# A change to a kernel

A Trainium2 kernel in raw Bass for eight cores. Each change is traced through the code before it is run; then its result is given, and at the end why.

## The inputs

From the reference program:

~~~python
D_MODEL = 1024
BATCH = 1
SEQ = 1024
DEPTH = 1
HEAD_DIM = 64
N_HEADS_A = 8
N_HEADS_B = 8
N_KV_B = 2
GQA_GROUP = N_HEADS_B // N_KV_B
D_A = N_HEADS_A * HEAD_DIM
D_B = N_HEADS_B * HEAD_DIM
D_KV_B = N_KV_B * HEAD_DIM
D_MIX = D_A + D_B
SPLITS = (D_A, 2 * D_A, 3 * D_A, 4 * D_A, 4 * D_A + D_B, 4 * D_A + D_B + D_KV_B, 4 * D_A + D_B + 2 * D_KV_B)
D_IN = 4 * D_A + 2 * D_B + 2 * D_KV_B
DIL_PATTERNS = ((128, 1), (512, 4), (2048, 16))
BLOCK = 128
GRID_W = 64
ROPE_THETA = 10000.0
N_BUCKETS = 32
MAX_DISTANCE = 1024
PLE_DIM = 256
EPS = 1e-6
NEG_INF = -1e30
kernel_name = "hybrid_dilated_gqa2drope_encoder_layer"
_drawn_inputs = setup_inputs
def setup_inputs(seed: int = 0) -> dict:
    key = jax.random.key(seed)
    ks = jax.random.split(key, 13)
    f32 = jnp.float32
    x = jax.random.normal(ks[0], (BATCH, SEQ, D_MODEL), f32)
    p = jax.random.normal(ks[1], (DEPTH, BATCH, SEQ, PLE_DIM), f32)
    ln_g = 1.0 + 0.02 * jax.random.normal(ks[2], (DEPTH, D_MODEL), f32)
    w_in = jax.random.normal(ks[3], (DEPTH, D_MODEL, D_IN), f32) * D_MODEL ** -0.5
    qn_a = 1.0 + 0.02 * jax.random.normal(ks[4], (DEPTH, HEAD_DIM), f32)
    kn_a = 1.0 + 0.02 * jax.random.normal(ks[5], (DEPTH, HEAD_DIM), f32)
    qn_b = 1.0 + 0.02 * jax.random.normal(ks[6], (DEPTH, HEAD_DIM), f32)
    kn_b = 1.0 + 0.02 * jax.random.normal(ks[7], (DEPTH, HEAD_DIM), f32)
    w_out = jax.random.normal(ks[8], (DEPTH, D_MIX, D_MODEL), f32) * D_MIX ** -0.5
    w_ple = jax.random.normal(ks[9], (DEPTH, PLE_DIM, D_MODEL), f32) * PLE_DIM ** -0.5
    w_pgate = jax.random.normal(ks[10], (DEPTH, D_MODEL, D_MODEL), f32) * D_MODEL ** -0.5
    rel_bias = 0.5 * jax.random.normal(ks[11], (N_BUCKETS, N_HEADS_A), f32)
    return {"x": x, "p": p, "ln_g": ln_g, "w_in": w_in, "qn_a": qn_a, "kn_a": kn_a,
            "qn_b": qn_b, "kn_b": kn_b, "w_out": w_out, "w_ple": w_ple,
            "w_pgate": w_pgate, "rel_bias": rel_bias}
def setup_inputs(seed=0):
    import zlib
    import numpy as np
    out = dict(_drawn_inputs(seed))
    spreads = {}
    factors = {'ln_g': 8.0,
     'qn_a': 8.0,
     'kn_a': 8.0,
     'qn_b': 8.0,
     'kn_b': 8.0,
     'rel_bias': 2.916,
     'p': 3.567,
     'w_ple': 3.582,
     'w_pgate': 5.101}
    for name, (base, spread) in spreads.items():
        noise = np.random.default_rng([zlib.crc32(name.encode()), seed]).standard_normal(out[name].shape)
        drawn = base * np.exp(spread * noise) if base else spread * noise
        out[name] = __import__('jax').numpy.asarray(drawn.astype(out[name].dtype))
    for name, factor in factors.items():
        out[name] = (out[name] * factor).astype(out[name].dtype)
    return out
~~~

## The kernel

This version passes the check below. Parts that the changes do not touch are left out, as marked.

~~~python
import math
from contextlib import ExitStack
import concourse.bass as bass
import numpy as np
from concourse import mybir
F32 = mybir.dt.float32
F32R = mybir.dt.float32r
ACT = mybir.ActivationFunctionType
ALU = mybir.AluOpType
AX = mybir.AxisListType
CORES = 8
P = 128
SEQ = 1024
D_MODEL = 1024
KT = D_MODEL // P
MT = SEQ // P
HD = 64
NA = NB = 8
NKV = 2
# ... lines 20 to 26 left out
KEYS_A = 2 * OWN + (RES - 1) * WIN
TILES_A = -(-KEYS_A // P)
LAST_A = KEYS_A - (TILES_A - 1) * P
PAD_A = TILES_A * P
# ... lines 31 to 34 left out
LAST_M = TILES_A - 1
TILE_ORDER = (LAST_M,) + tuple(range(LAST_M))
assert OWN == P and KEYS_A == 688 and TILES_A == 6 and LAST_A <= HD
# ... lines 38 to 46 left out
SLICES = []
for k in range(KT + 1):
    if k < KT:
        SLICES += [("in", k, KA, 512, TILES_A * (k == KT - 1))]
# ... lines 51 to 53 left out
def kvb(k):
    return ("in", k, KVB, 256, MT // 2 * (k == KT - 1))
# ... lines 56 to 58 left out
for step in range(KT):
# ... lines 60 to 67 left out
S_VA = len(SLICES)
SLICES += [("in", k, VA, 512, TILES_A * (k == KT - 1)) for k in range(KT)]
V_LAST = 3
STEPS += [range(S_VA + k, S_VA + k + 1) for k in range(KT - V_LAST)]
S_OUT = len(SLICES)
# ... lines 73 to 82 left out
assert S_OUT > LO_RING and (LO_RING - HI_RING) % 2 == 0
LO_CELLS = LO_RING + PAIRS - RING_PAIRS
ACC1, ACC2, ACC3 = 0, 8, 14
ACC_OUT = 20
LATE = 30
def in_pair(n):
    return S_OUT - LO_RING + 2 * n + 1 if n < LO_ONLY else S_OUT - RING_PAIRS + n
def lo_cell(s):
    if s < S_OUT:
        return s % LO_RING
    n = (s - S_OUT) % PAIRS
    return in_pair(n) % LO_RING if n < RING_PAIRS else LO_RING + n - RING_PAIRS
def by_pool(s):
    return S_OUT <= s < S_OUT + PAIRS or SLICES[s][0] == "in" and SLICES[s][2] == KVB
EARLY = 10
SPLIT_AT = {1: 10, 2: 11, 3: 12, 4: 13, 5: 14, 6: 15, 7: 16, 9: 17, 10: 18, 11: 19, 12: 20}
assert sorted(SPLIT_AT.values()) == list(range(EARLY, PAIRS))
def split_count(s):
# ... lines 101 to 108 stand in the diff
def stream_pieces():
    pieces = [("x", 0, -KT, KT + 512), ("w", 0, KA, 512), ("x", 0, 512, 512)]
    for s in range(1, S_OUT):
        _, k, c0, n, _ = SLICES[s]
        if s < S_GATES and c0 == KA:
            pieces.append(("x", k, 0, SEQ))
        pieces.append(("w", s, c0, n))
    return pieces
def stream_place(what, index, c0):
    at = 0
# ... lines 119 to 122 left out
def hybrid_layer(nc, stream, x_rows, pT, w_out, w_ple, w_pgate, rel_bias,
                 gains_c, ident_c, onehot_c, mask_c, cs_c, out):
    ctx = ExitStack()
    with ctx:
        def alloc(stack, name, shape, dt=F32):
            return stack.enter_context(nc.sbuf_tensor(name, shape, dt))
        def sem(name):
            return ctx.enter_context(nc.semaphore(name))
# ... lines 131 to 138 left out
        QBH = alloc(ctx, "QB_high", [P, NKV, NB // 2, P], F32R)
        QBL = alloc(ctx, "QB_low", [P, NKV, NB // 2, P], F32R)
        gates = alloc(ctx, "gates", [P, D_MODEL])
        x_n2 = alloc(ctx, "x_rows2", [P, D_MODEL])
        small = alloc(ctx, "small", [P, 256])
# ... lines 144 to 153 left out
        with ExitStack() as st:
            KTB = alloc(st, "KTB", [P, NKV, SEQ], F32R)
# ... lines 156 to 162 left out
        with ExitStack() as st:
            VB = alloc(st, "VB", [P, MT, NKV, 2 * HD], F32R)
# ... lines 165 to 175 left out
        with ExitStack() as st:
            alloc(st, "raw_0", [P, 8, 512])
            rawKB = alloc(st, "rawKB", [P, MT, NKV, HD])
# ... lines 179 to 181 left out
        with ExitStack() as st:
            VAT = alloc(st, "VA", [P, TILES_A, NA, 2 * HD], F32R)
        alloc(ctx, "place4", [P, TILES_A * NA * 2 * HD])
# ... lines 185 to 193 left out
        with ExitStack() as st:
            tab_k = alloc(st, "tab_k", [P, 4, MT, HD // 2])
# ... lines 196 to 199 left out
        cs = alloc(ctx, "cos_sin", [P, 2, MT, HD // 2])
# ... lines 201 to 203 left out
            hT = alloc(st, "hT", [P, KT, 2 * SEQ + HD], F32R)
        with ExitStack() as st:
            yT = alloc(st, "yT", [P, 2, KT, P], F32R)
            PT = alloc(st, "PT", [P, 2, MT, 2, P], F32R)
            U = alloc(st, "U", [P, BIASES, KEYS_A])
            ynat = alloc(st, "ynat", [P, D_MODEL])
            ysum = alloc(st, "y_sum", [P, 2, 4 * HD])
            with ExitStack() as inner:
                late_ht_in = alloc(inner, "late_ht_loaded", [P, HT_PAIRS, 2, 512])
            late_ht = alloc(st, "late_ht", [P, HT_PAIRS, 2, 512], F32R)
# ... lines 214 to 219 stand in the diff
        rstd = small[:, 26:26 + MT + 1]
        ones = small[:, 35:36]
        negmax = small[:, 40:56]
        den = small[:, 56:72]
        rden = small[:, 72:88]
        ss = small[:, 96:160].rearrange("p (i h) -> p i h", h=8)
        ssk = small[:, 160:176].rearrange("p (m h) -> p m h", h=NKV)
        relb = small[0:N_BUCKETS, 176:184]
        ps = ctx.enter_context(nc.psum_tensor("ps", [P, 8, 512], F32))
        gain_set = sem("gain_set")
        ident_in = sem("ident_in")
        warm_set = sem("warm_set")
        bias_in = sem("bias_in")
        tables_in = sem("tables_in")
        x_in = [sem(f"x_in{k}") for k in range(KT)]
        xn_in = [sem(f"xn_in{i}") for i in range(ROW_BUFFERS)]
        xn_sq = sem("xn_sq")
        x_first = [sem(f"x_first{i}") for i in range(2)]
        relb_split, onehot_set = sem("relb_split"), sem("onehot_set")
        x_hi, x_lo = sem("x_hi"), sem("x_lo")
        w_in_s = [sem(f"w_in_s{i}") for i in range(LO_CELLS)]
        w_hi, w_lo_pool, w_lo_dve = sem("w_hi"), sem("w_lo_pool"), sem("w_lo_dve")
        w_used, acc_ready = sem("w_used"), sem("acc_ready")
        strip_mm, strip_add, strip_out = sem("strip_mm"), sem("strip_add"), sem("strip_out")
        u_in = [sem(f"u_in{i}") for i in range(BIASES)]
        dve, pool = sem("dve"), sem("pool")
        ones_set = sem("ones_set")
        stat_sum = sem("stat_sum")
        x_root, rstd_ready = sem("x_root"), sem("rstd_ready")
        raw_act, raw_dve = sem("raw_act"), sem("raw_dve")
        item_sq, item_red, item_root, item_norm = sem("item_sq"), sem("item_red"), sem("item_root"), sem("item_norm")
# ... lines 251 to 257 stand in the diff
        s_ready, max_done, exp_done = sem("s_ready"), sem("max_done"), sem("exp_done")
        t_ready, pt_hi, pv_done = sem("t_ready"), sem("pt_hi"), sem("pv_done")
        pt_lo = sem("pt_lo")
        den_inv, gate_div, y_read, y_done = sem("den_inv"), sem("gate_div"), sem("y_read"), sem("y_done")
        yt_ready, yt_hi, yt_lo = sem("yt_ready"), sem("yt_hi"), sem("yt_lo")
        own_in, p_in, p_split = sem("own_in"), sem("p_in"), sem("p_split")
        xn_add, xn_t, xn_hi, xn_lo = sem("xn_add"), sem("xn_t"), sem("xn_hi"), sem("xn_lo")
        gate_ready = sem("gate_ready")
        sig_done, out_calc, out_dma = sem("sig_done"), sem("out_calc"), sem("out_dma")
# ... lines 267 to 273 left out
        def high(s):
            n, w = (s - S_OUT) % PAIRS, SLICES[s][3]
            if s < S_OUT:
# ... lines 277 to 282 left out
        def low(s):
            n, w = (s - S_OUT) % PAIRS, SLICES[s][3]
            if s < S_OUT or n < RING_PAIRS:
                return lo_ring[:, lo_cell(s), 0:w]
            return (late_ht, late_kb, late_vb)[late_place(n)][:, n - (IN_HT, IN_KB, IN_VB)[late_place(n)], 1, 0:w]
        def loaded(s):
            n, w = (s - S_OUT) % PAIRS, SLICES[s][3]
            if s < S_OUT or n < RING_PAIRS:
                return lo_ring_in[:, lo_cell(s), 0:w]
            return (late_ht_in, late_kb_in, late_vb_in)[late_place(n)][:, n - (IN_HT, IN_KB, IN_VB)[late_place(n)], 1, 0:w]
        def wait_used(eng, s):
            if SLICES[s][4]:
                eng.wait_ge(acc_ready, sum(q[4] for q in SLICES[:s + 1]))
# ... lines 296 to 299 left out
        def high_free(eng, s):
            if HI_RING <= s < S_OUT:
                wait_used(eng, s - HI_RING)
        def low_free(eng, s):
            n = s - S_OUT
# ... lines 305 to 309 left out
            elif n < IN_KB:
                eng.wait_ge(acc_ready, ACC_OUT)
# ... lines 312 to 321 left out
        def strip_bank(b):
            return ps[0:NA, 7 - b % 2, :]
        def item_bank(j):
            return ps[:, 7 - j % 2, :]
        def item_rows(i):
            return slice(0, HD if i == LAST_M else P)
        def stat_of(m):
            return slice(MT, MT + 1) if m == LAST_M else slice(m, m + 1)
        def item_sum_at(step):
            return SUM_STEP.index(step) if step in SUM_STEP else None
        def item_at(step):
            return ITEM_STEPS.index(step) if step in ITEM_STEPS else None
        def by_act(slices):
            return [s for s in slices if not by_pool(s)]
        def slices_of(step):
            if step < KT - 3:
                return by_act(STEPS[step + 2])
# ... lines 339 to 345 stand in the diff
            if i < TILES_A:
                n = P if i != TILES_A - 1 else LAST_A
                return [(bank[ROWS[g], :].rearrange("p (j n) -> p j n", n=P)[:, :, 0:n],
                         KTA[ROWS[g], g, :, i * P:i * P + n]) for g in range(2)]
            if i < 8:
                high = QAH if i == 6 else QBH
                return [(bank[ROWS[g], :].rearrange("p (j n) -> p j n", n=P), high[ROWS[r], g])
                        for g in range(2) for r in (g, 1 - g)]
            return [(bank[ROWS[g], :], KTB[ROWS[g], g, 512 * (i - 8):512 * (i - 8) + 512]) for g in range(NKV)]
        def item_lows(j):
            i = ITEM_ORDER[j]
            if i < TILES_A:
                return [(src, high, KTA[ROWS[1 - g], g, :, i * P:i * P + src.shape[2]])
                        for g, (src, high) in enumerate(item_highs(j))]
            if i < 8:
                low = QAL if i == 6 else QBL
                return [(src, high, low[ROWS[g], g]) for g, (src, high) in enumerate(item_highs(j)[::2])]
            return [(src, high, KTB[ROWS[1 - g], g, 512 * (i - 8):512 * (i - 8) + 512])
                    for g, (src, high) in enumerate(item_highs(j))]
# ... lines 365 to 371 left out
        def tiles_of(u):
            return TILES_A if u >= NB else MT
# ... lines 374 to 382 left out
        def s_banks(u):
            b = 6 if u % 2 == 0 else 0
            return ps[:, b:b + 2, :].rearrange("p b n -> p (b n)")
        def t_tiles(u, b):
            return range(4 * b, min(4 * b + 4, tiles_of(u)))
        def pt_place(u, b, part):
            n = len(t_tiles(u, b))
            return (ps[:, 2 + b, 0:n * P].rearrange("p (t q) -> p t q", q=P), PT[:, u % 2, 4 * b:4 * b + n, part, :])
        def y_bank(g):
            return ps[:, 4 + g % 2, :].rearrange("p (i d) -> p i d", d=2 * HD)
        def y_cols(g):
            c0 = D_MODEL // 2 + 256 * g if g < 2 else 256 * (g - 2)
            return slice(c0, c0 + 256)
        YT_PARTS = (((4, 5, 6, 7), 2), ((0, 1), 3), ((2, 3), 4))
        YT_BANKS = (6, 6, 1)
        OUT_BANKS = (7, 0)
        def yt_place(n, part):
# ... lines 400 to 406 stand in the diff
        def out_cols(n):
            c, c0, c1, _ = PARTS[n]
            return slice(512 * c + c0, 512 * c + c1)
        block = ctx.enter_context(nc.Block())
        @block.sync
        def _(sp):
            def piece(what, index, c0):
                at, n = stream_place(what, index, c0)
                return stream[at:at + P * n].rearrange("(p n) -> p n", n=n)
# ... lines 416 to 423 left out
            for s in range(S_GATES):
                _, k, c0, _, _ = SLICES[s]
                if s == 0:
# ... lines 427 to 431 left out
                    continue
# ... lines 433 to 437 left out
            for dst, src, arrived in constants:
                sp.dma_start(dst, src).then_inc(arrived, 16)
            for s in range(STEPS[1].stop, S_OUT + 2):
# ... lines 441 to 443 left out
            for s in range(S_OUT + 2, S_OUT + 8):
                load_slice(s)
            sp.wait_ge(kb_norm, 1)
# ... lines 447 to 457 left out
            for s in range(S_OUT + 8, S_OUT + IN_KB):
# ... lines 459 to 463 left out
            for s in range(S_OUT + IN_KB, S_OUT + IN_VB):
                load_slice(s)
            load_bias(BIASES)
            for s in range(S_OUT + IN_VB, S_OUT + PAIRS):
# ... lines 468 to 470 left out
            for s in range(S_OUT + PAIRS, NS):
                load_slice(s)
            for n in range(len(PARTS)):
                sp.wait_ge(out_calc, n + 1)
                sp.dma_start(out[:, out_cols(n)], ofin[:, out_cols(n)]).then_inc(out_dma, 16)
            sp.wait_ge(out_dma, 16 * len(PARTS))
        @block.gpsimd
        def _(gp):
            n = [0]
            def link(ins):
                n[0] += 1
                ins.then_inc(pool, 1)
                gp.wait_ge(pool, n[0])
            gp.memset(msx, 1.0)
            gp.memset(ones, 1.0).then_inc(ones_set, 1)
            def zero_pad(j):
                if j < 2:
                    gp.wait_ge(t_ready, 2 * (NB - 2 + j) + 2)
                gp.memset(probs[:, j * PAD_A + KEYS_A:(j + 1) * PAD_A], 0.0).then_inc(pad_zero, 1)
            def split_slice(s):
                slice_in(gp, s)
                high_free(gp, s)
                link(gp.tensor_copy(high(s), loaded(s)))
                gp.tensor_tensor(low(s), loaded(s), high(s).bitcast(F32), ALU.subtract).then_inc(w_lo_pool, 1)
            def divide_gate(g):
                gt = gates[:, y_cols(g)].rearrange("p (i d) -> p i d", d=HD)
                gp.wait_ge(den_inv, g + 1)
                gp.wait_ge(gate_silu, 1)
                gp.tensor_tensor(gt, gt, rden[:, 4 * g:4 * g + 4].unsqueeze(2).broadcast_to([P, 4, HD]), ALU.mult)\
                    .then_inc(gate_div, 1)
            def gate_heads(g):
                gp.wait_ge(y_read, g + 1)
                gp.wait_ge(gate_div, g + 1)
                gp.tensor_tensor(ynat[:, y_cols(g)], ysum[:, g % 2, :], gates[:, y_cols(g)], ALU.mult)\
                    .then_inc(y_done, 1)
            def split_p():
                gp.wait_ge(p_in, 16)
                link(gp.tensor_copy(pTr[:, 0], pTs[:, :, :]))
                gp.tensor_tensor(pTr[:, 1], pTs[:, :, :], pTr[:, 0].bitcast(F32), ALU.subtract).then_inc(p_split, 1)
            for s in range(S_GATES, S_VA):
                if s == STEPS[2].stop:
                    gp.wait_ge(bias_in, 48)
# ... lines 513 to 519 stand in the diff
                if u == NB - 1:
                    zero_pad(0)
                if u % 4 == 1 and u >= 5:
                    gate_heads(u // 4 - 1)
                if u == NB - 1:
                    zero_pad(1)
                if u % 4 == 3 and u < UNITS - 1:
                    divide_gate(u // 4)
                if u == 0:
                    zero_pad(2)
                if u == 8:
                    split_p()
                if u in SPLIT_AT:
                    split_slice(S_OUT + SPLIT_AT[u])
# ... lines 534 to 536 left out
        def _(act):
            def hi_slice(s):
                slice_in(act, s)
                high_free(act, s)
                act.activation(high(s), loaded(s), ACT.Copy).then_inc(w_hi, 1)
# ... lines 542 to 550 left out
            act.wait_ge(ones_set, 1)
            act.activation(small[:, 36:37], ones, ACT.Sqrt)
            for s in range(S_GATES):
                _, k, col, _, _ = SLICES[s]
                if s == 0:
                    for c in range(2):
                        c0, c1 = 512 * c, 512 * c + 512
                        act.wait_ge(x_first[c], 16)
                        act.activation(x_part(0, 0, c0, c1), x_raw(0, c0, c1), ACT.Copy, scale=x_raw(0, -KT, 1 - KT))\
# ... lines 560 to 562 left out
                    continue
                if col == KA:
                    act.wait_ge(gain_set, 1)
                    act.wait_ge(x_in[k], 16)
                    act.activation(x_part(0, k, 0, SEQ), x_raw(k, 0, SEQ), ACT.Copy, scale=gT[:, k:k + 1])\
# ... lines 568 to 576 left out
            for m in range(0, 8, 2):
                act.wait_ge(acc_ready, ACC1 + m + 1)
                act.activation(raw[:, m, :], ps[:, m, :], ACT.Copy).then_inc(raw_act, 1)
# ... lines 580 to 586 left out
            def item_rooted(j):
                i = ITEM_ORDER[j]
                rows = item_rows(i)
                act.wait_ge(item_red, j + 1)
                act.wait_ge(stat_sum, 3 if 4 <= i < TILES_A else 2 if 1 <= i < 4 else 1)
                act.activation(ss[rows, i, :], ss[rows, i, :], ACT.Sqrt,
                               bias=eps64[rows, stat_of(i if i < TILES_A else 0)]).then_inc(item_root, 1)
            def item_high(j):
                act.wait_ge(item_t, j + 1)
                if j == 8:
                    act.wait_ge(strip_out, 16)
                for src, dst in item_highs(j):
                    ins = act.activation(dst, src, ACT.Copy)
# ... lines 600 to 616 stand in the diff
                    act.activation(gates[:, 512 * c:512 * c + 512], ps[:, 4 + c, :], ACT.Copy,
                                   scale=rstd[:, 0:1]).then_inc(gate_done, 1)
            def kb_square():
                act.wait_ge(kb_raw, MT // 2)
                act.wait_ge(item_norm, ITEM_ORDER.index(7) + 1)
                act.activation(rope_tmp[:, :, :].rearrange("p t n -> p (t n)"),
                               rawKB[:, :, :, :].rearrange("p m h d -> p (m h d)"), ACT.Square).then_inc(kb_sq, 1)
            for step in range(2 * KT):
                if step < KT and item_sum_at(step - 1) is not None:
                    item_rooted(item_sum_at(step - 1))
                if step == 6:
# ... lines 628 to 639 stand in the diff
                    item_squares(item_sum_at(step + 1))
                for s in slices_of(step):
                    hi_slice(s)
                if item_at(step) is not None and step != KT - 1:
                    item_high(item_at(step))
                for m in SQUARES.get(step, ()):
                    square_rows(m)
                for m in SQUARES.get(step, ()):
                    if m + ROW_BUFFERS < MT:
                        load_rows(m + ROW_BUFFERS)
                if step == KT:
                    kb_square()
# ... lines 652 to 660 stand in the diff
                rows, src = slice(0, P), ps[:, m, :]
                if m == LAST_M:
                    act.activation(va_end[:, :], ps[HD:, m, :], ACT.Copy).then_inc(va_end_out, 1)
                    act.wait_ge(va_end_sum, 1)
                    rows, src = slice(0, HD), va_end[:, :]
                act.activation(VAT[rows, m, :, 0:HD], src.rearrange("p (h d) -> p h d", d=HD), ACT.Copy,
                               scale=rstd[rows, stat_of(m)]).then_inc(va_hi, 1)
            def exp(u):
                dilated = unit(u)[0]
                act.wait_ge(max_done, u + 1)
# ... lines 671 to 673 left out
                src = e if dilated else s_banks(u)
                act.activation(e, src, ACT.Exp, bias=negmax[:, u:u + 1], scale=-1.0, accum_out=den[:, u:u + 1])\
                    .then_inc(exp_done, 1)
            def pt_high(u, b):
                act.wait_ge(t_ready, 2 * u + b + 1)
                if u >= 2 and b == 0:
                    act.wait_ge(pv_done, u - 1)
                src, dst = pt_place(u, b, 0)
                act.activation(dst, src, ACT.Copy).then_inc(pt_hi, 1)
            def yt_high(n):
                act.wait_ge(yt_ready, n + 1)
# ... lines 685 to 691 stand in the diff
                    pt_high(0, 0)
                    pt_high(0, 1)
                va_high(m)
            for u in range(UNITS):
                if u == UNITS - 3:
                    yt_high(0)
                for b in range(2 if u else 0):
                    pt_high(u, b)
                if u + 2 < UNITS:
                    exp(u + 2)
            yt_high(1)
            for q in range(PAIRS, LATE):
                if q == PAIRS + 3:
                    yt_high(2)
                hi_slice(S_OUT + q)
            for c in range(2):
                act.wait_ge(xn_t, c + 1)
                act.activation(xnT[:, 0, 4 * c:4 * c + 4, :], ps[:, 2 + c, :].rearrange("p (j n) -> p j n", n=P),
                               ACT.Copy).then_inc(xn_hi, 1)
            for q in range(LATE, NS - S_OUT):
                hi_slice(S_OUT + q)
            for n in range(len(PARTS)):
# ... lines 714 to 716 left out
        def _(dv):
# ... lines 718 to 729 left out
            def tables():
# ... lines 731 to 734 left out
                for t, (tab, odd) in enumerate(((0, 0), (1, 1), (1, 0), (0, 1))):
                    dv.tensor_tensor(tab_q[:, t], cs[:, tab, 0], gains[:, 2, odd::2], ALU.mult)
                    ins = dv.tensor_tensor(tab_k[:, t], cs[:, tab],
                                           gains[:, 3, odd::2].unsqueeze(1).broadcast_to([P, MT, HD // 2]),
# ... lines 739 to 767 left out
            for m in range(1, 8, 2):
                dv.wait_ge(acc_ready, ACC1 + m + 1)
                if m == LAST_M:
                    link(dv.tensor_copy(raw[0:HD, m, :], ps[HD:, m, :]))
                    dv.tensor_tensor(raw[0:HD, m, :], ps[0:HD, m, :], raw[0:HD, m, :], ALU.add).then_inc(raw_dve, 1)
                elif m < 7:
                    dv.tensor_copy(raw[:, m, :], ps[:, m, :]).then_inc(raw_dve, 1)
                else:
                    dv.tensor_copy(raw[:, m, :].rearrange("p (j g d) -> p g j d", g=NKV, d=HD),
                                   ps[:, m, :].rearrange("p (g j d) -> p g j d", g=NKV, d=HD)).then_inc(raw_dve, 1)
# ... lines 778 to 784 left out
            def item_sums(j):
                i = ITEM_ORDER[j]
                dv.wait_ge(item_sq, j + 1)
                rows = item_rows(i)
                dv.tensor_reduce(ss[rows, i, :], sq[rows, j % 2, :].rearrange("p (h d) -> p h d", d=HD), AX.X, ALU.add)\
                    .then_inc(item_red, 1)
# ... lines 791 to 808 left out
            def item_low(j):
                dv.wait_ge(item_hi, j + 1)
                for src, high, dst in item_lows(j):
                    ins = dv.tensor_tensor(dst, src, high.bitcast(F32), ALU.subtract)
                ins.then_inc(item_lo, 1)
            def strip_sum(b):
                n0, n1 = 512 * b, min(512 * b + 512, STRIP)
                dv.wait_ge(strip_mm, b + 1)
                dv.tensor_tensor(strip_s[:, n0:n1], strip_bank(b)[:, 0:n1 - n0], strip_s[:, n0:n1], ALU.add)\
                    .then_inc(strip_add, 1)
            def row_stats(c0, c1):
                dv.wait_ge(xn_sq, min(c1, MT))
                if c1 > MT:
# ... lines 822 to 831 stand in the diff
            def dense_key_sums():
                dv.wait_ge(kb_sq, 1)
                kb2 = rope_tmp[:, :, :].rearrange("p t n -> p (t n)").rearrange("p (i d) -> p i d", d=HD)
                link(dv.tensor_reduce(ssk.rearrange("p m h -> p (m h)"), kb2, AX.X, ALU.add))
                dv.tensor_tensor(ssk, ssk, eps64[:, 0:MT].unsqueeze(2).broadcast_to([P, MT, NKV]), ALU.add)\
                    .then_inc(kb_sum, 1)
            def dense_keys():
                kb = rawKB[:, :, :, :].rearrange("p m h d -> p (m h) d")
                dv.wait_ge(kb_root, 1)
                link(dv.reciprocal(ssk, ssk))
                link(dv.tensor_tensor(kb, kb, ssk.rearrange("p m h -> p (m h)").unsqueeze(2)
                                      .broadcast_to([P, MT * NKV, HD]), ALU.mult))
                tmp = rope_tmp[:, :, :].rearrange("p t (m h d) -> p t m h d", h=NKV, d=HD // 2)
                rope(rawKB[:, :, :, 0::2], rawKB[:, :, :, 1::2],
                     lambda t: tab_k[:, t].unsqueeze(2).broadcast_to([P, MT, NKV, HD // 2]),
                     tmp[:, 0], tmp[:, 1]).then_inc(kb_norm, 1)
            for step in range(2 * KT):
                if step < KT and item_sum_at(step - 1) is not None:
# ... lines 850 to 879 stand in the diff
                    dense_key_sums()
                if step == KT + 1:
                    dense_keys()
            def va_low(i):
                m = TILE_ORDER[i]
                rows, src = slice(0, P), ps[:, m, :]
                if m == LAST_M:
                    dv.wait_ge(va_end_out, 1)
                    dv.tensor_tensor(va_end[:, :], ps[0:HD, m, :], va_end[:, :], ALU.add).then_inc(va_end_sum, 1)
                    rows, src = slice(0, HD), va_end[:, :]
                dv.wait_ge(va_hi, i + 1)
                dv.scalar_tensor_tensor(out=VAT[rows, m, :, HD:], in0=src.rearrange("p (h d) -> p h d", d=HD),
                                        scalar=rstd[rows, stat_of(m)], in1=VAT[rows, m, :, 0:HD].bitcast(F32),
                                        op0=ALU.mult, op1=ALU.subtract).then_inc(va_lo, 1)
            def largest(u):
# ... lines 895 to 903 left out
                dv.tensor_tensor_reduce(out=probs_of(u), in0=s_banks(u)[:, 0:KEYS_A], in1=bias,
                                        scale=1.0, scalar=3e38, op0=ALU.add, op1=ALU.min,
                                        accum_out=negmax[:, u:u + 1]).then_inc(max_done, 1)
            def pt_low(u, b):
                dv.wait_ge(pt_hi, 2 * u + b + 1)
                src, dst = pt_place(u, b, 1)
                dv.tensor_tensor(dst, src, pt_place(u, b, 0)[1].bitcast(F32), ALU.subtract).then_inc(pt_lo, 1)
# ... lines 911 to 920 left out
            def yt_low(i):
                dv.wait_ge(yt_hi, i + 1)
                src, dst = yt_place(i, 1)
                dv.tensor_tensor(dst, src, yt_place(i, 0)[1].bitcast(F32), ALU.subtract).then_inc(yt_lo, 1)
            for m in range(TILES_A):
# ... lines 926 to 929 left out
                if m == TILES_A - 1:
# ... lines 931 to 947 left out
            def add_x(c):
                cols = slice(512 * c, 512 * c + 512)
                dv.wait_ge(acc_ready, ACC_OUT + c + 1)
                if c == 0:
                    dv.wait_ge(own_in, 16)
                dv.tensor_tensor(xnew[:, cols], ps[:, OUT_BANKS[c], :], xo[:, cols], ALU.add).then_inc(xn_add, 1)
            def xn_low():
                for c in range(2):
                    dv.wait_ge(xn_hi, c + 1)
                    dv.tensor_tensor(xnT[:, 1, 4 * c:4 * c + 4, :], ps[:, 2 + c, :].rearrange("p (j n) -> p j n", n=P),
                                     xnT[:, 0, 4 * c:4 * c + 4, :].bitcast(F32), ALU.subtract).then_inc(xn_lo, 1)
            for q in range(PAIRS, NS - S_OUT):
# ... lines 960 to 967 left out
                lo_slice(S_OUT + q)
            for i, (c, c0, c1, _) in enumerate(PARTS):
                cols = out_cols(i)
                dv.wait_ge(sig_done, i + 1)
                link(dv.tensor_tensor(sg[:, cols], ps[:, 4 + c, c0:c1], sg[:, cols], ALU.mult))
                dv.tensor_tensor(ofin[:, cols], sg[:, cols], xnew[:, cols], ALU.add).then_inc(out_calc, 1)
        @block.tensor
        def _(pe):
# ... lines 976 to 983 left out
            def project(s, tiles, bank0, used=True):
                _, k, _, w, done = SLICES[s]
                rhs = [high(s), low(s)]
                for m in tiles:
                    if w == 512:
                        dst, first, signal = ps[:, bank0 + m, :], k == 0, bool(done)
                    else:
                        dst = ps[:, m // 2, w * (m % 2):w * (m % 2) + w]
                        first, signal = k == 0 and m % 2 == 0, done and m % 2 == 1
                    if k == 0:
                        bank_free(s, bank0 + m if w == 512 else m // 2)
                    if w == 512 and m == LAST_M:
                        ins = product_last(dst, k, rhs, first, k == KT - 1)
                    else:
                        ins = product(dst, [x_part(part, k, m * P, (m + 1) * P) for part in range(2)],
                                      rhs, first, k == KT - 1, w != 512)
                    if signal:
                        ins.then_inc(acc_ready, 1)
                if used and not done:
                    ins.then_inc(w_used, 1)
            def bank_free(s, b):
                if s < S_GATES:
                    return
# ... lines 1007 to 1013 stand in the diff
            for _ in range(WARM_UP):
                pe.matmul(ps[:, 0, 0:WARM_COLS], gates[:, 0:P], gates[:, 0:WARM_COLS], start=True, stop=True)
            def first_slice(k):
                w_parts = [high(k), low(k)]
                for part_x, part_w in ((0, 0), (1, 0), (0, 1)):
                    for m in range(TILES_A):
                        if part_x + part_w == 0 and m % 4 == 0:
                            pe.wait_ge(x_hi, k + 2 if k else m // 4 + 1)
                            pe.wait_ge(w_hi, k + 1)
# ... lines 1023 to 1026 left out
                        if m < LAST_M:
                            pe.matmul(ps[:, m, :], x_part(part_x, k, m * P, (m + 1) * P), w_parts[part_w],
                                      start=k + part_x + part_w == 0, stop=False)
                product_last(ps[:, LAST_M, :], k, w_parts, k == 0, False)\
                    .then_inc(w_used, 1)
            for s in range(S_GATES):
                _, k, c0, _, _ = SLICES[s]
                if s < 2:
                    first_slice(s)
                    continue
# ... lines 1037 to 1039 left out
                project(s, range(TILES_A) if c0 == KA else (0,), {KA: 0, QA: 6, QB: 7}[c0])
# ... lines 1041 to 1053 left out
            def transpose_item(j):
                i = ITEM_ORDER[j]
                if j < 8:
                    pe.wait_ge(item_norm, j + 1)
                else:
                    pe.wait_ge(kb_norm, 1)
                if j < 3:
                    pe.wait_ge(strip_add, j + 1)
                if j >= 2:
                    pe.wait_ge(item_lo, j - 1)
                for t in range(4):
                    if i < 8:
                        src = raw[item_rows(i), i, t * P:(t + 1) * P]
                    else:
                        src = rawKB[:, 4 * (i - 8) + t, :, :].rearrange("p h d -> p (h d)")
                    n = src.shape[0]
                    ins = pe.transpose(item_bank(j)[:, t * P:t * P + n], src, ident[0:n, 0:n])
                ins.then_inc(item_t, 1)
            def scores(u):
# ... lines 1073 to 1077 left out
                    pe.wait_ge(va_lo, 3)
                else:
                    pe.wait_ge(exp_done if u - 2 < NB else max_done, u - 1)
                for c0 in (0, 512):
                    c1 = min(c0 + 512, keys_of(u))
                    dst = s_banks(u)[:, c0:c1]
                    high, low = (QAH, QAL) if dilated else (QBH, QBL)
                    keys = KTA[:, g, pair, c0:c1] if dilated else KTB[:, g, c0:c1]
                    pe.matmul(dst, high[:, g, pair, :], keys, start=True, stop=False)
                    ins = pe.matmul(dst, low[:, g, pair, :], keys, start=False, stop=True)
# ... lines 1088 to 1098 stand in the diff
            def transpose_probs(u):
                pe.wait_ge(exp_done, u + 1)
                if u >= NB:
                    pe.wait_ge(pad_zero, min(u - NB + 2, 3))
                for b in range(2):
                    if u >= 1:
                        pe.wait_ge(pt_lo, 2 * (u - 1) + b + 1)
                    elif b == 0:
                        pe.wait_ge(va_lo, 5)
                    for kt in t_tiles(u, b):
                        ins = pe.transpose(ps[:, 2 + b, (kt % 4) * P:(kt % 4 + 1) * P],
                                           padded_of(u)[:, kt * P:(kt + 1) * P], ident[:, :])
                    ins.then_inc(t_ready, 1)
            def values(u):
                dilated, h, _, _ = unit(u)
# ... lines 1114 to 1119 stand in the diff
                    pe.wait_ge(va_zero, 1)
                for kt in range(tiles_of(u)):
                    v = VAT[:, kt, h, :] if dilated else VB[:, kt, h // 4, :]
                    for part in range(2):
                        ins = pe.matmul(y_bank(u // 4)[:, u % 4, :], PT[:, u % 2, kt, part, :], v,
                                        start=kt + part == 0, stop=kt + part == tiles_of(u))
                ins.then_inc(pv_done, 1)
            def transpose_y(n):
                blocks, groups = YT_PARTS[n]
                pe.wait_ge(y_done, groups)
# ... lines 1130 to 1133 left out
                for j in blocks:
                    ins = pe.transpose(ps[:, YT_BANKS[n], (j % 4) * P:(j % 4 + 1) * P],
                                       ynat[:, j * P:(j + 1) * P], ident[:, :])
                ins.then_inc(yt_ready, 1)
            last = (S_OUT - 3, S_OUT - 2, S_OUT - 1)
            for s in last:
                wait_split(pe, s)
            for i, m in enumerate(TILE_ORDER):
                if i == 2:
                    scores(0)
                for s in last:
                    project(s, (m,), 0, i == TILES_A - 1)
                    if i == 4 and s == last[0]:
                        scores(1)
                    if i == TILES_A - 1 and s == last[0]:
                        scores(2)
                    if i == TILES_A - 1 and s == last[1]:
                        transpose_probs(0)
            out_at = [0]
            def out_product():
                s = S_OUT + out_at[0]
# ... lines 1155 to 1161 left out
                ins = product(ps[:, OUT_BANKS[c], :], [yT[:, part, k, :] for part in range(2)],
                              [high(s), low(s)], k == 4, k == 3)
                ins.then_inc(acc_ready if SLICES[s][4] else w_used, 1)
# ... lines 1165 to 1185 left out
            def embed(c):
                for k in range(2):
                    s = S_PLE + 2 * c + k
                    wait_split(pe, s)
                    ins = product(ps[:, 4 + c, :], [pTr[:, part, k, :] for part in range(2)],
                                  [high(s), low(s)], k == 0, k == 1)
                    ins.then_inc(acc_ready if SLICES[s][4] else w_used, 1)
            def transpose_xnew(c):
                pe.wait_ge(xn_add, c + 1)
                for j in range(4):
                    ins = pe.transpose(ps[:, 2 + c, j * P:(j + 1) * P],
# ... lines 1197 to 1203 left out
            for n, (c, c0, c1, _) in enumerate(PARTS):
# ... lines 1205 to 1235 left out
def shape_constants(core):
# ... lines 1237 to 1247 left out
    return {"ident_c": np.eye(P, dtype=np.float32), "onehot_c": np.concatenate([onehot, onehot]),
            "mask_c": np.repeat(mask[None, :], NA, axis=0),
            "cs_c": np.stack([f(ang).astype(np.float32).reshape(MT, P, HD // 2).transpose(1, 0, 2)
# ... lines 1251 to 1267 left out
    for core in range(CORES):
# ... lines 1269 to 1282 left out
    for core in range(CORES):
        out[0, token_order(core)[:OWN]] = res.results[core]["out_d"]
    return out
~~~

## The check

Each version is built for the chip and then run in the instruction-level simulator with its race detector on. The run must end, and the outputs must be finite and agree with the reference within bounds. A version can fail by a data race, a semaphore race, a deadlock, NaN or inf, wrong values, a read of memory that it has not written, or a refusal by the build. The simulator fills memory that was never written with NaN and refuses most reads of bytes that still belong to an earlier tile. The race detector takes semaphore waits and drains, with what follows from them, as order. Queue order serves between TensorE's matmuls and transposes, except in the row-tile case below; on another engine it does not order a compute instruction's write after an earlier compute instruction's read, whatever the distance. It also counts as data races, when nothing orders them, two engines on one PSUM bank and 32-partition quadrant, reads included; two matmuls from different row tiles of one tiling mode into one bank and quadrant; and two Pool instructions in which different Q7 cores both read or both write the same 16 partitions, the cores being counted from each operand's start partition. A wait on an engine's compute instruction covers its earlier compute instructions. Most reads of SBUF or PSUM bytes last written under another tensor's name are refused, padding included.

## Change 1, to the kernel above

~~~diff
--- before.py
+++ after.py
@@ -101,8 +101,8 @@
     return sum(by_pool(q) == by_pool(s) for q in range(s + 1))
 ITEM_ORDER = (0, 6, 7, 1, 2, 3, 4, 5, 8, 9)
 SUM_STEP = (0, 1, 2, 4, 5, 6, 7, 8)
-STRIP_STEPS = {1: 0, 2: 1, 4: 2}
-ITEM_STEPS = (2, 3, 5, 6, 7, 8, 9, 10, 13, 14)
+STRIP_STEPS = {1: 0, 2: 1, 3: 2}
+ITEM_STEPS = (2, 3, 5, 6, 7, 8, 9, 10, 12, 13)
 ROW_BUFFERS = 3
 SQUARES = {0: (0,), 1: (1, 2), 2: (3,), 3: (4,), 4: (5, 6), 5: (7,)}
 STATS = {0: (0, 1), 3: (1, 4), 5: (4, MT + 1)}
@@ -214,6 +214,7 @@
             pTs = alloc(st, "pT_stage", [P, 2, P])
             pTr = alloc(st, "pT_split", [P, 2, 2, P], F32R)
         xn = x_n + [x_n2]
+        rawV = x_n2[:, :].rearrange("p (m c) -> p m c", c=NKV * HD)
         gT = small[:, 0:8]
         msx = small[:, 8:8 + MT + 1]
         eps64 = small[:, 17:17 + MT + 1]
@@ -251,7 +252,8 @@
         kb_sq, kb_sum, kb_root, kb_norm = sem("kb_sq"), sem("kb_sum"), sem("kb_root"), sem("kb_norm")
         gate_silu = sem("gate_silu")
         item_t, item_hi, item_lo = sem("item_t"), sem("item_hi"), sem("item_lo")
-        kb_raw, vb_hi, vb_lo, gate_done = sem("kb_raw"), sem("vb_hi"), sem("vb_lo"), sem("gate_done")
+        kb_raw, v_raw, gate_done = sem("kb_raw"), sem("v_raw"), sem("gate_done")
+        vb_hi, vb_lo = sem("vb_hi"), sem("vb_lo")
         va_end_out, va_end_sum = sem("va_end_out"), sem("va_end_sum")
         va_hi, va_lo = sem("va_hi"), sem("va_lo")
         low_zero, pad_zero, va_zero = sem("low_zero"), sem("pad_zero"), sem("va_zero")
@@ -339,7 +341,7 @@
             gates_7 = by_act(STEPS[KT - 1])
             if step < KT - 1:
                 return gates_7[:2] if step == KT - 3 else gates_7[2:] + [S_VA]
-            return range(S_VA + step - KT + 2, min(S_VA + step - KT + 3, S_OUT))
+            return [S_VA + k for k in {KT - 1: (1,), KT: (2,), KT + 1: (3, 4), KT + 2: (5,), KT + 3: (6, 7)}.get(step, ())]
         ROWS = [slice(0, HD), slice(HD, P)]
         def item_highs(j):
             i, bank = ITEM_ORDER[j], item_bank(j)
@@ -400,7 +402,7 @@
             blocks = YT_PARTS[n][0]
             bank = ps[:, YT_BANKS[n], :].rearrange("p (j n) -> p j n", n=P)
             return bank[:, blocks[0] % 4:blocks[0] % 4 + len(blocks)], yT[:, part, blocks[0]:blocks[-1] + 1, :]
-        PARTS = ((0, 0, 512, 6), (1, 0, 256, 7), (1, 256, 512, 0))
+        PARTS = ((0, 0, 512, 6), (1, 0, 384, 7), (1, 384, 512, 0))
         def gate_bank(n):
             _, c0, c1, bank = PARTS[n]
             return ps[:, bank, 0:c1 - c0]
@@ -513,7 +515,7 @@
                     gp.tensor_copy(onehot[:, :], onehot_in[:, :]).then_inc(onehot_set, 1)
                 if by_pool(s):
                     split_slice(s)
-            gp.wait_ge(kb_norm, 1)
+            gp.wait_ge(vb_lo, MT)
             for s in range(S_OUT, S_OUT + EARLY):
                 split_slice(s)
             for u in range(UNITS):
@@ -600,17 +602,17 @@
                 ins.then_inc(item_hi, 1)
             item_squares(0)
             item_squares(1)
-            def kv_out():
+            def keys_out():
                 for b in range(MT // 2):
                     act.wait_ge(acc_ready, ACC2 + b + 1)
                     kv = ps[:, b, :].rearrange("p (t c) -> p t c", t=2)
                     act.activation(rawKB[:, 2 * b:2 * b + 2, :, :].rearrange("p t h d -> p t (h d)"),
                                    kv[:, :, 0:NKV * HD], ACT.Copy).then_inc(kb_raw, 1)
-                    for t in range(2):
-                        m = 2 * b + t
-                        act.activation(VB[:, m, :, 0:HD],
-                                       kv[:, t, NKV * HD:].rearrange("p (h d) -> p h d", d=HD),
-                                       ACT.Copy, scale=rstd[:, m:m + 1]).then_inc(vb_hi, 1)
+            def vb_high():
+                act.wait_ge(v_raw, MT // 2)
+                for m in range(MT):
+                    act.activation(VB[:, m, :, 0:HD], rawV[:, m, :].rearrange("p (h d) -> p h d", d=HD),
+                                   ACT.Copy, scale=rstd[:, m:m + 1]).then_inc(vb_hi, 1)
             def gates_out():
                 for c in range(2):
                     act.wait_ge(acc_ready, ACC2 + 5 + c)
@@ -628,12 +630,12 @@
                     act.wait_ge(stat_sum, 3)
                     act.activation(rstd, msx, ACT.Sqrt).then_inc(x_root, 1)
                 if step == KT - 1:
+                    keys_out()
+                    item_high(item_at(step))
                     act.wait_ge(rstd_ready, 1)
-                    kv_out()
+                    gates_out()
                     item_rooted(6)
-                    item_high(item_at(step))
                     item_squares(7)
-                    gates_out()
                 if step == KT:
                     item_rooted(7)
                 if item_sum_at(step + 1) is not None and 0 < step < KT - 1:
@@ -652,9 +654,12 @@
                 if step == KT + 1:
                     act.wait_ge(kb_sum, 1)
                     act.activation(ssk, ssk, ACT.Sqrt).then_inc(kb_root, 1)
-                if step == KT + 4:
+                if step == KT + 3:
                     act.wait_ge(gate_done, 2)
                     act.activation(gates[:, :], gates[:, :], ACT.Silu).then_inc(gate_silu, 1)
+                    vb_high()
+                    act.wait_ge(ones_set, 1)
+                    act.activation(small[:, 36:37], ones, ACT.Exp)
             def va_high(i):
                 m = TILE_ORDER[i]
                 act.wait_ge(acc_ready, ACC3 + i + 1)
@@ -685,7 +690,7 @@
                 src, dst = yt_place(n, 0)
                 act.activation(dst, src, ACT.Copy).then_inc(yt_hi, 1)
             for m in range(TILES_A):
-                if m == 2:
+                if m == 3:
                     exp(0)
                 if m == TILES_A - 1:
                     exp(1)
@@ -822,10 +827,15 @@
                     link(dv.tensor_copy(msx[0:HD, MT:], msx[P - HD:, MT - 1:MT]))
                 link(dv.tensor_scalar(msx[:, c0:c1], msx[:, c0:c1], 1.0 / D_MODEL, EPS, ALU.mult, ALU.add))
                 dv.tensor_scalar(eps64[:, c0:c1], msx[:, c0:c1], HD * EPS, None, ALU.mult).then_inc(stat_sum, 1)
+            def values_out():
+                for b in range(MT // 2):
+                    dv.wait_ge(kb_raw, b + 1)
+                    kv = ps[:, b, :].rearrange("p (t c) -> p t c", t=2)
+                    dv.tensor_copy(rawV[:, 2 * b:2 * b + 2, :], kv[:, :, NKV * HD:]).then_inc(v_raw, 1)
             def vb_low():
                 for m in range(MT):
-                    dv.wait_ge(vb_hi, 2 * (m // 2) + 2)
-                    src = ps[:, m // 2, :].rearrange("p (t g h d) -> p t g h d", t=2, g=2, d=HD)[:, m % 2, 1]
+                    dv.wait_ge(vb_hi, m + 1)
+                    src = rawV[:, m, :].rearrange("p (h d) -> p h d", d=HD)
                     dv.scalar_tensor_tensor(out=VB[:, m, :, HD:], in0=src, scalar=rstd[:, m:m + 1],
                                             in1=VB[:, m, :, 0:HD].bitcast(F32), op0=ALU.mult,
                                             op1=ALU.subtract).then_inc(vb_lo, 1)
@@ -850,30 +860,36 @@
                     item_normed(item_sum_at(step - 1))
                 if step == KT:
                     item_normed(7)
+                if step == KT - 1:
+                    values_out()
                 if item_sum_at(step) is not None and step < KT:
                     item_sums(item_sum_at(step))
                 if step == 6:
                     dv.wait_ge(x_root, 1)
                     dv.reciprocal(rstd, rstd).then_inc(rstd_ready, 1)
                     dv.wait_ge(rstd_ready, 1)
-                if step in STRIP_STEPS:
+                if step in STRIP_STEPS and step < 3:
                     strip_sum(STRIP_STEPS[step])
                 if step == KT - 1:
-                    vb_low()
+                    item_low(item_at(step))
                     item_normed(6)
-                    item_low(item_at(step))
-                    item_sums(7)
                 for s in slices_of(step):
                     lo_slice(s)
+                if step == 3:
+                    strip_sum(STRIP_STEPS[step])
+                if step == KT - 1:
+                    item_sums(7)
+                if step == KT + 3:
+                    vb_low()
                 if step == 0:
                     row_stats(*STATS[step])
                     bias_table()
                     tables()
+                if item_at(step) is not None and step != KT - 1:
+                    item_low(item_at(step))
                 if step == KT + 5:
                     dv.wait_ge(item_t, N_ITEMS)
                     dv.memset(VAT[HD:, LAST_M].bitcast(F32), 0.0).then_inc(va_zero, 1)
-                if item_at(step) is not None and step != KT - 1:
-                    item_low(item_at(step))
                 if step in STATS and step:
                     row_stats(*STATS[step])
                 if step == KT:
@@ -1007,7 +1023,7 @@
                 if s < S_VA:
                     pe.wait_ge(raw_dve if b % 2 else raw_act, b // 2 + 1)
                 elif b < 4:
-                    pe.wait_ge(vb_lo, 2 * b + 2)
+                    pe.wait_ge(v_raw, b + 1)
                 else:
                     pe.wait_ge(gate_done, b - 3)
             pe.wait_ge(warm_set, 1)
@@ -1088,11 +1104,16 @@
                 ins.then_inc(s_ready, 1)
             pe.wait_ge(ident_in, 16)
             for step in range(2 * KT):
-                if item_at(step) is not None:
+                if item_at(step) is not None and step != KT + 4:
                     transpose_item(item_at(step))
                 for s in STEPS[step] if step < len(STEPS) else ():
                     c0 = SLICES[s][2]
                     wait_split(pe, s)
+                    if step == KT + 4:
+                        project(s, range(3), 0, False)
+                        transpose_item(item_at(step))
+                        project(s, range(3, TILES_A), 0)
+                        continue
                     project(s, range({KVB: MT, VA: TILES_A}.get(c0, 1)), {GA: 4, GB: 5}.get(c0, 0))
                     if s == STEPS[step][0] and step in STRIP_STEPS:
                         strip(STRIP_STEPS[step])
@@ -1114,6 +1135,7 @@
                 pe.wait_ge(pt_lo, 2 * u + 2)
                 if u == 0:
                     pe.wait_ge(va_lo, TILES_A)
+                    pe.wait_ge(vb_lo, MT)
                 if u % 4 == 0 and u >= 8:
                     pe.wait_ge(y_read, u // 4 - 1)
                 if u == NB:
~~~

### Trace

1. The diff, hunk by hunk.
- `STRIP_STEPS` moves strip 2 from step 4 to 3; `ITEM_STEPS` moves items 8 and 9 from steps 13, 14 to 12, 13 (banks 7 and 6).
- `rawV` is a view of `x_n2` as [P, 8, 128]; new semaphore `v_raw`.
- `slices_of` redistributes the splits of S_VA+1..7.
- `PARTS` becomes widths 512, 384, 128.
- Pool waits `vb_lo` 8 instead of `kb_norm` 1.
- ACT: `kv_out` becomes `keys_out` and `vb_high`; step 7 is reordered; Silu moves to step 11, followed by `vb_high` and an Exp into `small[:, 36:37]`; `exp(0)` moves to m == 3.
- DVE: new `values_out`; `vb_low` reads `rawV` at step 11; strip 2, `item_low` and `item_sums(7)` are reordered.
- PE: `bank_free` waits `v_raw`; step 12 is cut around `transpose_item`; `values` gains a wait on `vb_lo`.

2. Shapes and ranges. 8 × 128 = 1024 columns, exactly `x_n2`. `rawV[:, 2 * b:2 * b + 2, :]` and `kv[:, :, NKV * HD:]` are both [P, 2, 128], fp32, PSUM to SBUF on DVE. In `vb_low`, in0, in1 and the scalar all start at partition 0. The new `PARTS` cover 0..384 and 384..512, each inside one bank. These close.

3. Does `values_out` overwrite a row still in use? Buffer 2 of three takes rows 2 and 5; row 8 would be next, but `m + ROW_BUFFERS < MT` stops it. Row 5 is squared by ACT at step 4. DVE waits `kb_raw`, incremented by ACT at step 7, so all earlier ACT work is covered. The bytes keep the tensor name `x_rows2`. Closed before the write.

4. Could another tensor or DMA take `x_n2` between step 7 and the `vb_low` reads at step 11? The visible uses are `xn` and `rawV` only. The binding of `xo` is left out, and so are the SP lines after `sp.wait_ge(kb_norm, 1)`. SP now passes that wait before `vb_low`, so a load there into bytes used by `rawV` would race. No printed line names such a target. `x_n2` is allocated on `ctx`, not a scoped stack, so no printed scope reuses its place. Left as a residual.

5. PSUM banks 0..3. ACT reads the keys of bank b, then increments `kb_raw`. DVE waits `kb_raw` b+1 before reading the same bank, so the two engines do not meet on it. `v_raw` b+1 then frees the bank for S_VA on PE, and that transitively covers ACT's read. Banks 4 and 5 still wait `gate_done` 1 and 2. Closed by `pe.wait_ge(v_raw, b + 1)`.

6. The value chain. `v_raw` reaches 4, only from DVE; `vb_high` waits 4. `vb_hi` goes 1..8, only from ACT, and `vb_low` waits m+1. That wait follows ACT's wait on `v_raw`, so DVE's read of its own earlier write is ordered. `vb_lo` reaches 8. `values(0)` waits it, so VB is complete before PE's first read. `rstd` is ready before `gates_out`, hence before `vb_high`. High and low both scale the same raw values, so their sum is unchanged.

7. Step 7 moves `keys_out` ahead of the `rstd_ready` wait. Is an order lost for `rawKB`, which shares space? ACT first runs `item_rooted(5)`, waiting `item_red` 6, produced by DVE at step 6 before the reciprocal. Only the reciprocal itself and ACT's Sqrt before it, which DVE awaits by `x_root`, drop out, and neither touches `rawKB`. Closed.

8. Step 7 for a cycle. DVE: `item_normed(5)`, `values_out`, `item_sums(6)`, `item_low(4)`, `item_normed(6)`, `lo_slice` S_VA+1, `item_sums(7)`. ACT: `item_rooted(5)`, `keys_out`, `item_high(4)`, `gates_out`, `item_rooted(6)`, `item_squares(7)`, then the high of S_VA+1. `item_hi` 5 precedes ACT's wait on `item_red` 7, which DVE posts before `item_low(4)`. `gates_out` waits `acc_ready` 13 and 14 from PE slices split at steps 5 and 6. DVE's low of S_VA+1 waits for ACT, whose preceding work needs only earlier DVE work. No cycle.

9. Split schedule: step 6 gives S_VA, then 1; 2; 3, 4; 5; 6, 7. All eight appear once and in order. Could the highs overrun the ring? With the highs of step 8, PE can consume S_VA+0..2; its item 7 needs `item_norm` 8 and `item_lo` 6, both from DVE step 8. With step 9 PE can consume 3 and 4. So S_VA+7 needs a ring of at least 3. The size is left out; earlier splits run two steps ahead with several slices a step, which already needs more.

10. PE step 12. S_VA+4 has k = 4 and done = 0. `project(s, range(3), 0, False)` does not increment `w_used`; the second call does so once. Item 8 uses bank 7, apart from banks 0..5, so no `first_mm` bits of the open groups are cleared; the Trainium skill's PSUM page limits that clearing to the bank and quadrants written. Item 8 waits `kb_norm` 1 (DVE step 9) and `item_lo` 7 (`item_low(6)`, DVE step 9). Neither needs S_VA+4 finished.

11. Items at the end. Item 9 at step 13 waits `item_lo` 8, from step 10. ACT's `item_high(8)` keeps `strip_out`. At step 13 DVE runs `item_low(9)` and then waits `item_t` before the `VAT` memset; PE issues item 9 without needing that memset. Closed.

12. Strip 2 at step 3 uses bank 7, where item 0 was placed at step 2. PE must wait for `item_low(0)`. The body of `strip` is left out. In the earlier version, step 4's first ACT/DVE slice had its low at DVE step 2, before `item_low(0)`; the split wait did not supply that order, which points to a wait inside `strip`. DVE adds it after step 3's low slices; PE needs `strip_add` 3 only at item 2, step 5. No cycle visible.

13. Pool's new wait. DVE's `kb_norm` is at step 9 and `vb_low` at step 11, so `vb_lo` 8 covers everything the old wait did. The S_VA lows come from DVE, not Pool, so nothing before `vb_low` needs these late splits.

14. The Exp writes column 36, outside `rstd` (26..34), `ones` (35) and `negmax` (40 on). The earlier Sqrt write is ordered through ACT increments which DVE waited on and ACT's later waits on DVE. `ones_set` is already met. Silu reads `gates` after both `gate_done` increments and still increments `gate_silu` once.

15. `exp(0)` at m == 3. The earlier order needed `largest(0)` before DVE's `va_low(2)`, else it would have been stuck. ACT now does `va_high(2)` first; PE computes that tile after `scores(0)` without waiting for `exp(0)`. `scores(1)` needs `va_lo` 3, which that order supplies. `scores(2)` comes in the last tile, after `exp(0)`. Closed.

16. Weighing. No printed line gives a race, cycle or missing write. The riskiest new access is `rawV` in `x_n2`; its write is closed by `dv.wait_ge(kb_raw, b + 1)` and its readers by `v_raw` and `vb_hi`. The residual risks are an unseen load into those bytes after `kb_norm`, and strip 2 in bank 7, either of which would be a data race. The forecast is a pass.

Verdict before the run: it passes the check (chance of passing: 77 in 100).

### Result

The version passed the check.

## Why change 1 passed

A near version failed with a data race:

~~~text
PsumBankConflict: PSUM bank conflict (core 0): DVE READ(ps) and the earlier Activation READ(ps) both use PSUM bank 0, partitions 0-31, and nothing orders them: the earlier instruction is Activation instruction #98 and engine DVE is only synchronized with Activation instructions through #97.
Prior Instruction I-666 : ACT Activation wait:S[acc_ready]>=9 out=[dt.float32@rawKB_set:[[1024, 128], [1, 256]]] in=[dt.float32@ps_set:[[4096, 128], [256, 2], [1, 128]], 0, 1, 0] func=ActivationFunctionType.Copy  update:S[kb_raw]++1
[cut]
~~~

From that version to this one:

~~~diff
--- before.py
+++ after.py
@@ -830,5 +830,5 @@
             def values_out():
                 for b in range(MT // 2):
-                    dv.wait_ge(acc_ready, ACC2 + b + 1)
+                    dv.wait_ge(kb_raw, b + 1)
                     kv = ps[:, b, :].rearrange("p (t c) -> p t c", t=2)
                     dv.tensor_copy(rawV[:, 2 * b:2 * b + 2, :], kv[:, :, NKV * HD:]).then_inc(v_raw, 1)
@@ -1024,5 +1024,4 @@
                     pe.wait_ge(raw_dve if b % 2 else raw_act, b // 2 + 1)
                 elif b < 4:
-                    pe.wait_ge(kb_raw, b + 1)
                     pe.wait_ge(v_raw, b + 1)
                 else:
~~~

The place most easily broken is PSUM banks 0 to 3 at step 7, where two engines now empty each accumulator: ACT copies the key half into `rawKB`, DVE copies the value half into `rawV`. The columns are disjoint, but the check counts two engines on one bank and quadrant as a race, reads included, and the Trainium skill's PSUM page measures ScalarE-read against VectorE-read as a collision even at disjoint columns.

`dv.wait_ge(kb_raw, b + 1)` keeps them apart: ACT increments `kb_raw` on the copy that reads bank b, and only then does DVE read it. PE's next write to the bank waits `v_raw` b+1, which covers ACT's read through DVE's wait, so the dropped `kb_raw` wait on PE is not needed.

The near version let DVE start at `acc_ready` ACC2 + b + 1, the same event that releases ACT's copy. Its message names that pair: a DVE read of bank 0 against Activation instruction #98, the copy into `rawKB` waiting `acc_ready` >= 9 (ACC2 is 8, b is 0), with DVE synchronized only through #97. In the earlier kernel ACT read both halves, and `vb_low` waited `vb_hi` at both tiles of the bank before DVE read it.

On a chip. No chip run of this version is shown, and a pass in the simulator leaves that open.

The trace in hindsight. Step 5 decided it: it closes the ACT and DVE reads by DVE's wait on `kb_raw`, the protection whose absence failed the near version, and PE's write by `v_raw`, which the near version also waited on. The recounts hold: `vb_lo` 8, `acc_ready` 13 and 14 for `gates_out`, eight splits in order, `item_norm` 8 and `item_lo` 6 for item 7.

Steps 4, 9 and 12 rested on left-out lines: the SP loads after `kb_norm`, the ring size and the body of `strip`. Step 12 inferred its wait from the old schedule. The pass settles those doubts for the simulator: no load or strip 2 write was reported as racing.

To carry over. When one engine's evacuation of a PSUM bank is divided between ACT and DVE, check that a semaphore orders the two reads of each bank, even for disjoint columns, and that the wait freeing the bank for TensorE covers both readers.
